# A change to a kernel

A Trainium2 kernel in raw Bass. Each change is traced through the code before it is run; then its result is given, and at the end why.

## The inputs

From the reference program:

~~~python
D_MODEL = 1024
BATCH = 1
SEQ = 512
DEPTH = 2
N_A_LAYERS = DEPTH // 2
N_B_LAYERS = DEPTH - N_A_LAYERS
EPS = 1e-6
A_HEADS = 8
A_DK = 128
A_DV = 256
A_QK_W = A_HEADS * A_DK
A_V_W = A_HEADS * A_DV
A_CONV_CH = 2 * A_QK_W + A_V_W
A_IN_W = A_CONV_CH + A_V_W + 2 * A_HEADS
CONV_W = 4
CHUNK = 64
B_Q_HEADS = 32
B_KV_HEADS = 4
B_GROUP = B_Q_HEADS // B_KV_HEADS
B_HD = 64
B_W = B_Q_HEADS * B_HD
B_KV_W = B_KV_HEADS * B_HD
WINDOW = 128
BLOCK = 128
N_BUCKETS = 32
MAX_DIST = 128
DEPTH_2 = 1
N_META = 16
D_MIX = D_MODEL
M_HEADS = 4
M_HEAD_DIM = (D_MIX // 2) // M_HEADS
M_WIDTH = M_HEADS * M_HEAD_DIM
F_HEADS = 8
F_HEAD_DIM = (D_MIX - M_WIDTH) // F_HEADS
F_WIDTH = F_HEADS * F_HEAD_DIM
Q_BLOCK = 128
PROJ_SIZES = (M_WIDTH, M_WIDTH, M_WIDTH, M_WIDTH, M_HEADS, M_HEADS, F_WIDTH, F_WIDTH, F_WIDTH, F_HEADS)
PROJ_DIM = 4 * M_WIDTH + 2 * M_HEADS + 3 * F_WIDTH + F_HEADS
PEER_HEADS = 8
N_KEYS = 128
N_EXPERTS = N_KEYS * N_KEYS
PEER_TOPK = 16
PEER_QDIM = 256
def setup_inputs(seed=0):
    out = dict(first_inputs(seed))
    for name, value in second_inputs(seed + 1).items():
        if name != "x":
            out[name + "_2"] = value
    return out
def setup_inputs(seed=0):
    import zlib
    import numpy as np
    out = dict(_drawn_inputs(seed))
    spreads = {}
    factors = {'a_norm': 2.738,
     'a_o_gain': 4.501,
     'kv_norm': 8.0,
     'k_gain': 8.0,
     'b_norm': 8.0,
     'b_q_gain': 8.0,
     'b_sinks': 64.0,
     'norm_mix_2': 20.936,
     'b_igate_2': 64.0,
     'm_out_norm_2': 64.0,
     'f_q_norm_2': 51.681,
     'f_k_norm_2': 55.971,
     'norm_ffn_2': 64.0,
     'conv_qk_2': 5.828,
     'peer_u_2': 2.865}
    for name, (base, spread) in spreads.items():
        noise = np.random.default_rng([zlib.crc32(name.encode()), seed]).standard_normal(out[name].shape)
        drawn = base * np.exp(spread * noise) if base else spread * noise
        out[name] = __import__('jax').numpy.asarray(drawn.astype(out[name].dtype))
    for name, factor in factors.items():
        out[name] = (out[name] * factor).astype(out[name].dtype)
    return out
~~~

## The kernel

This version passes the check below. Parts that the changes do not touch are left out, as marked.

~~~python
from contextlib import ExitStack, contextmanager, nullcontext
import numpy as np
import concourse.bass as bass
from concourse import mybir
F32 = mybir.dt.float32
U32 = mybir.dt.uint32
F32R = mybir.dt.float32r
ACT = mybir.ActivationFunctionType
ALU = mybir.AluOpType
AX = mybir.AxisListType
P = 128
D = 1024
KD = D // P
T = 512
TT = T // P
EPS = 1e-6
NEG = -1e30
HA, DK, DV = 8, 128, 256
QKV_TILES = (2 * HA * DK + HA * DV) // P
# ... lines 20 to 26 left out
C_IDENT, C_ROW, C_MHALF = 0, 128, 256
C_KEPT = C_MHALF + 1
C_ONES, C_HALVES, C_LE, C_LEVEL = 0, 128, 256, 384
# ... lines 30 to 33 left out
C_COLUMN = C_FLIP + P
C_HEADS = C_COLUMN + HA * HA
C_EARLY = C_HEADS + 2 * HB - 2
R_SEL, R_BUCKET, R_WINDOW = 0, 8 * P, 8 * P + 384
# ... lines 38 to 42 left out
V_ALOG, V_DT, V_BI = 44, 45, 46
V_WIDTH = 47
def shape_constants():
    kept, c = np.zeros((P, C_KEPT), np.float32), np.zeros((P, C_EARLY), np.float32)
# ... lines 47 to 71 left out
class Chain:
    def __init__(self, eng, sem, base=0):
        self.eng, self.sem, self.base, self.n = eng, sem, base, 0
    def __call__(self, ins):
        ins.then_inc(self.sem, 1)
        self.n += 1
        self.eng.wait_ge(self.sem, self.base + self.n)
class Marks:
    def __init__(self, eng, sem):
        self.eng, self.sem, self.n = eng, sem, 0
# ... lines 82 to 88 left out
    def __init__(self, nc, stack):
        self.nc, self.stack = nc, stack
# ... lines 91 to 94 left out
    def together(self):
        with ExitStack() as ctx:
            self.shared = ctx, ctx.enter_context(self.nc.Block())
            yield
            self.shared = None
    def stage(self):
        return ExitStack() if self.shared is None else nullcontext(self.shared[0])
    def open_block(self, ctx):
        return ctx.enter_context(self.nc.Block()) if self.shared is None else self.shared[1]
def sb(nc, ctx, name, shape, dt=F32, side=None):
    return ctx.enter_context(nc.sbuf_tensor(name, shape, dt, side=side))
def sb_parts(nc, ctx, name, shape, side=None):
    return [sb(nc, ctx, f"{name}_{part}", shape, F32R, side) for part in ("hi", "lo")]
def matmul_parts(nc, out, lhs, rhs, start, stop):
    nc.tensor.matmul(out, lhs[0], rhs[0], start=start, stop=False)
    nc.tensor.matmul(out, lhs[0], rhs[1], start=False, stop=False)
    return nc.tensor.matmul(out, lhs[1], rhs[0], start=False, stop=stop)
def rounded_view(nc, name, shape, offset):
    return nc.alloc_sbuf_tensor_at(name, shape, F32R, offset=offset)
def banks(nc, ctx, name, n):
    return [ctx.enter_context(nc.psum_tensor(f"{name}{i}", [P, 512], F32)) for i in range(n)]
def stage_load(nc, core, a):
    loaded = nc.alloc_semaphore("loaded")
# ... lines 118 to 130 left out
        def _(dve):
            nc.vector.memset(core.eps[:, 0:1], EPS)
            nc.vector.memset(core.eps[:, 1:2], 64 * EPS)
def stage_norm(nc, core, tag, tiles, gain, h_t, natural=None, whole=None):
    sem = lambda n: nc.alloc_semaphore(f"{tag}_{n}")
    squared, meaned, rooted, scaled, turned, stored, hi_ready, split, own_squared = map(sem, (
        "squared", "meaned", "rooted", "scaled", "turned", "stored", "hi_ready", "split", "vector_squared"))
# ... lines 138 to 143 left out
        ring = sb(nc, ctx, f"{tag}_full", [P, 2, 4 * P]) if whole is None else None
        own_junk = (ring[:, :, :] if whole is None else whole[:, 0:2, :]).rearrange("p a t -> p (a t)")
        ps = banks(nc, ctx, f"{tag}_ps", 4)
        block = core.open_block(ctx)
# ... lines 148 to 178 left out
        def _(pool):
            for i, (x, rows, _c) in enumerate(tiles):
                pool.wait_ge(meaned, i + 1)
                nc.gpsimd.tensor_tensor(ss[0:rows, 2, i:i + 1], ss[0:rows, 1, i:i + 1],
                                        core.c[0:rows, C_MHALF:C_MHALF + 1], ALU.pow).then_inc(rooted, 1)
# ... lines 184 to 232 left out
    def __init__(self, w, kt, n0=None, chunks=None, groups=None):
        self.view, self.n0, self.groups, self.parts = w_view(w, kt), n0, groups, kt // 4
        self.k, self.n = (KD, 256) if groups is None else (4, 512)
        self.chunks = chunks if groups is None else len(groups) * self.parts
# ... lines 237 to 245 left out
        self.raw, self.raw_at = [], []
# ... lines 247 to 249 left out
        self.loaded = [nc.alloc_semaphore(f"weights_loaded{b}") for b in range(2)]
        self.plan, self.at, self.filled = plan, -1, 0
    def order(self, sp, w, c, b):
        sp.dma_start(w.shaped(self.raw[b]), w.source(c)).then_inc(self.loaded[b], 16)
# ... lines 254 to 261 left out
class Split:
    POOL = 512
    def __init__(self, nc, core, ctx, tag, shared_opening=False):
        self.nc, self.ring, self.w = nc, core.ring, core.ring.take()
        self.base = self.ring.filled
        self.after = self.ring.plan[self.ring.at + 1] if self.ring.at + 1 < len(self.ring.plan) else None
        self.hi, self.lo = ([sb(nc, ctx, f"{tag}_w_{part}{b}", [P, 2048], F32R) for b in range(2)] for part in ("hi", "lo"))
        self.hi_ready, self.ready = nc.alloc_semaphore(f"{tag}_w_hi"), nc.alloc_semaphore(f"{tag}_w_split")
        self.opened, self.opened_hi = (nc.alloc_semaphore(f"{tag}_w_opened"), nc.alloc_semaphore(f"{tag}_w_opened_hi")) if shared_opening else (None, None)
    def parts(self, b):
        return self.w.shaped(self.hi[b]), self.w.shaped(self.lo[b])
# ... lines 273 to 299 left out
        rest = slice(self.POOL, 2048)
# ... lines 301 to 306 left out
        def one(b, cols=slice(0, 2048)):
# ... lines 308 to 324 left out
def products_t(nc, pe, split, h_t, spans, ps, done, free):
    ns = len(spans)
    split.wait_opened(pe)
    with pe.Fori(0, split.w.chunks // 2) as i:
        for b in range(2):
            pe.wait_ge(split.ready, 2 * i + b + 1)
            hi, lo = split.parts(b)
# ... lines 332 to 339 left out
def stage_proj_t(nc, core, tag, h_t, out, spans):
    done, free = (nc.alloc_semaphore(f"{tag}_{n}") for n in ("product", "bank_free"))
    ns = len(spans)
    with core.stage() as ctx:
        split = Split(nc, core, ctx, tag, shared_opening=True)
        pairs = split.w.chunks // 2
        ps = banks(nc, ctx, f"{tag}_ps", 4)
        block = core.open_block(ctx)
        @block.sync
        def _(sp):
            split.loads(sp)
        @block.gpsimd
        def _(pool):
            split.split_lo(pool)
        @block.tensor
        def _(pe):
            products_t(nc, pe, split, h_t, spans, ps, done, free)
# ... lines 357 to 376 left out
def stage_proj_conv(nc, core, tag, h_t, taps, out, spans, width, shared_opening=True):
    done, free, conved, step, zeroed, activated = (
        nc.alloc_semaphore(f"{tag}_{n}") for n in ("product", "bank_free", "conved", "conv_step", "zeroed", "activated"))
    ns = len(spans)
    with core.stage() as ctx:
        split = Split(nc, core, ctx, tag, shared_opening)
        pairs = split.w.chunks // 2
        xp = sb(nc, ctx, f"{tag}_xp", [P, 2, 3 + width])
        y = sb(nc, ctx, f"{tag}_y", [P, 2, width])
        ps = banks(nc, ctx, f"{tag}_ps", 4)
        block = core.open_block(ctx)
        @block.sync
        def _(sp):
            split.loads(sp)
        @block.gpsimd
        def _(pool):
            split.split_lo(pool)
        @block.tensor
        def _(pe):
            products_t(nc, pe, split, h_t, spans, ps, done, free)
        @block.scalar
        def _(act):
            def tiles(i, last):
                for j in range(4):
                    for si, (c0, cw) in enumerate(spans):
                        u = j * ns + si
                        act.wait_ge(done, i * 4 * ns + u + 1)
                        if si == 0:
                            act.wait_ge(conved, i * 4 + j + 1)
                        nc.scalar.activation(xp[:, j % 2, 3 + c0:3 + c0 + cw], ps[u % 4][:, 0:cw], ACT.Copy).then_inc(free, 1)
                    if j % 2 and not last:
                        split.split_hi(act, i + 1, j // 2)
                    act.wait_ge(conved, i * 4 + j + 3)
                    nc.scalar.activation(out[:, bass.ds(i * 4 + j, 1), :], y[:, j % 2:j % 2 + 1, :], ACT.Silu).then_inc(activated, 1)
# ... lines 411 to 416 left out
            act.wait_ge(zeroed, 1)
# ... lines 418 to 422 left out
        def _(dve):
            dve.sem_inc(conved, 2)
            dve.sem_inc(activated, 2)
            if shared_opening:
                split.open_vector(dve)
            nc.vector.memset(xp[:, :, 0:3], 0.0).then_inc(zeroed, 1)
            with dve.Fori(0, pairs) as i:
                for j in range(4):
                    tap = lambda k: taps[:, bass.ds(i * 4 + j, 1), k]
                    row, to = xp[:, j % 2, :], y[:, j % 2, :]
                    dve.wait_ge(free, 4 + i * 4 * ns + (j + 1) * ns)
                    dve.wait_ge(activated, i * 4 + j + 1)
                    nc.vector.tensor_scalar(to, row[:, 3:3 + width], tap(3), None, ALU.mult).then_inc(step, 1)
                    for k in range(3):
                        dve.wait_ge(step, i * 12 + j * 3 + k + 1)
                        last = nc.vector.scalar_tensor_tensor(to, row[:, k:k + width], tap(k), to, ALU.mult, ALU.add)
# ... lines 439 to 572 stand in the diff
     turned, turn_copied, kdec_ready, t_scaled, w_ready, w_copied, vnew_ready, vnew_copied, out_ready, out_read, s_ready,
     step, adj_ready) = map(sem, (
        "rowcast", "exp_g", "decayed", "gramed", "masked", "weighted", "qk_ready", "qdec_ready", "level_ready", "x_ready", "x_copied",
        "mx_ready", "m_ready", "turned", "turn_copied", "kdec_ready", "t_scaled", "w_ready", "w_copied", "vnew_ready", "vnew_copied",
        "out_ready", "out_read", "s_ready", "step", "adjusted"))
    ident = core.c[:, C_IDENT:C_IDENT + P]
    q_t = lambda h: qk_in[:, h, :]
    k_t = lambda h: qk_in[:, HA + h, :]
    v_t = lambda h, j: v[:, 2 * h + j, :]
# ... lines 582 to 584 left out
    def halves(ap, n):
        b = 1 << n
        parts = ap.rearrange("p (a two b) -> p a two b", two=2, b=b)
# ... lines 588 to 590 left out
    with core.stage() as ctx:
# ... lines 592 to 594 left out
        tb, tbg, kn, kd, wt, qd, qk, eg = (two(n) for n in ("tb", "tbg", "kn", "kd", "wt", "qd", "qk", "eg"))
        vn, vnew, st, junk = two("vn", TT * DV), two("vnew", DV), two("st", DV), two("junk", DV)
        ba, bb, bc, bd = (banks(nc, ctx, f"dc_p{n}", 2) for n in "abcd")
        block = core.open_block(ctx)
        @block.tensor
        def _(pe):
            def turn(h, n):
# ... lines 602 to 606 left out
                src = k_t(h) if n == 0 else v_t(h, n - 1)
# ... lines 608 to 803 left out
    core = Core(nc, stack)
    core.c = core.keep("consts", [P, C_KEPT])
    core.v = core.keep("v128_sb", [P, V_WIDTH])
    core.x = core.keep("x_sb", [P, TT, D])
    core.eps = core.keep("eps_sb", [P, 2])
    core.ring = Ring(nc, core, weights_plan(a))
    return core
def open_early(nc, core, ctx):
    core.e = sb(nc, ctx, "early_consts", [P, C_EARLY])
    core.r = sb(nc, ctx, "c32_sb", [32, R_KEPT])
    core.ta = sb(nc, ctx, "taps_a_sb", [P, QKV_TILES, 4])
    core.tm = sb(nc, ctx, "taps_m_sb", [P, 2 * HM, 4])
def products_n(nc, pe, w, split, h_t, tiles, ps, c, free, done, spent, finished=None, h_ready=None):
# ... lines 817 to 821 left out
    hi, lo = split.parts(c % 2)
    for i, (rows, col) in enumerate(tiles):
# ... lines 824 to 848 left out
def stage_proj_n(nc, core, tag, h_t, tiles, engine, emit, whole=None, beside=None):
    product, taken, spent, h_hi, h_split = (nc.alloc_semaphore(f"{tag}_{n}") for n in ("product", "taken", "spent", "h_hi", "h_split"))
    nt = len(tiles)
    with core.stage() as ctx:
        split = Split(nc, core, ctx, tag, shared_opening=whole is None)
# ... lines 854 to 856 left out
        ps = banks(nc, ctx, f"{tag}_ps", 8)
        block = core.open_block(ctx)
        @block.sync
        def _(sp):
            split.loads(sp)
        @block.gpsimd
        def _(pool):
            split.split_lo(pool)
# ... lines 865 to 885 left out
        def split_hi(eng):
            for c in range(0 if whole is not None else 1 if beside is None else 2, w.chunks):
                if c >= 2:
                    wait_spent(eng, w, c - 2, nt, product, spent)
                split.split_hi(eng, c // 2, c % 2)
# ... lines 891 to 917 left out
def add_to_x(nc, core, width=512):
# ... lines 919 to 923 left out
    sem = lambda n: nc.alloc_semaphore(f"do_{n}")
    gain_loaded, spent, h_hi, h_split = map(sem, ("gain_loaded", "spent", "h_hi", "h_split"))
    meaned, rooted, product, gated, normed, mixed, step, turned, taken = map(
        sem, ("meaned", "rooted", "product", "gated", "normed", "mixed", "step", "turned", "taken"))
    with core.stage() as ctx:
        split = Split(nc, core, ctx, "do")
        h_t = sb_parts(nc, ctx, "do_h", [P, KD, T])
        rstd = sb(nc, ctx, "do_rstd", [P, 2, TT * HA])
        sil = sb(nc, ctx, "do_sil", [P, 2, 512])
        on = sb(nc, ctx, "do_on", [P, 2, 512])
        gb = sb(nc, ctx, "do_gain", [P, DV])
        ps, pt = banks(nc, ctx, "do_ps", 6), banks(nc, ctx, "do_pt", 2)
        block = core.open_block(ctx)
# ... lines 937 to 939 left out
        def _(sp):
            sp.dma_start(gb[:, :], gain.partition_broadcast(P)).then_inc(gain_loaded, 16)
            split.loads(sp)
# ... lines 943 to 962 left out
        def _(pool):
            pool.wait_ge(meaned, 1)
            nc.gpsimd.tensor_tensor(rstd[:, 1, :], rstd[:, 0, :], core.c[:, C_MHALF:C_MHALF + 1].to_broadcast([P, TT * HA]),
                                    ALU.pow).then_inc(rooted, 1)
            split.split_lo(pool)
# ... lines 968 to 1006 left out
    sem = lambda n: nc.alloc_semaphore(f"sk_{n}")
    squared, step, meaned, rooted, normed, turned, taken, gained = map(
        sem, ("squared", "step", "meaned", "rooted", "normed", "turned", "taken", "gained"))
    flipped, kept = map(sem, ("flipped", "kept"))
    KW = KVB * HD
    with core.stage() as ctx:
        sq = sb(nc, ctx, "sk_sq", [P, TT, KW])
# ... lines 1014 to 1016 left out
        ps = banks(nc, ctx, "sk_ps", 4)
        pv = ps[0:2]
        flip = core.e[:, C_FLIP:C_FLIP + P]
        block = core.open_block(ctx)
        @block.scalar
        def _(act):
            nc.scalar.activation(sq[:, :, :], kv[:, :, 0:KW], ACT.Square).then_inc(squared, 1)
            for n in range(2):
                act.wait_ge(flipped, n + 1)
                nc.scalar.activation(kv[:, 2 * n:2 * n + 2, KW:2 * KW], pv[n][:, :].rearrange("p (i d) -> p i d", i=2), ACT.Copy).then_inc(kept, 1)
        @block.gpsimd
        def _(pool):
            pool.wait_ge(meaned, 1)
            nc.gpsimd.tensor_tensor(r[:, 2, :], r[:, 1, :], core.c[:, C_MHALF:C_MHALF + 1].to_broadcast([P, TT * KVB]),
                                    ALU.pow).then_inc(rooted, 1)
# ... lines 1032 to 1060 left out
def stage_head_scale(nc, core, tag, q_t, tiles, cols, out, bank=None):
    sem = lambda n: nc.alloc_semaphore(f"{tag}_{n}")
    squared, summed, rooted, inverted = map(sem, ("squared", "summed", "rooted", "inverted"))
    w = len(cols) * 2 * tiles
    with core.stage() as ctx:
        sq = sb(nc, ctx, f"{tag}_sq", [P, 2, T])
        rt = sb(nc, ctx, f"{tag}_rt", [P, w])
        ps = banks(nc, ctx, f"{tag}_ps", 1)[0] if bank is None else bank
        block = core.open_block(ctx)
# ... lines 1070 to 1086 left out
        def _(dve):
            dve.wait_ge(rooted, 1)
            nc.vector.reciprocal(out.rearrange("p i h -> p (i h)"), rt[:, :]).then_inc(inverted, 1)
    return inverted
class Bias:
    def __init__(self, nc, core):
        self.nc, self.core = nc, core
        self.loaded, self.product, self.masked, self.stored = (
            nc.alloc_semaphore(f"rb_{n}") for n in ("loaded", "product", "masked", "stored"))
# ... lines 1096 to 1102 left out
            def _(sp):
                sp.dma_start(rb[:, :], rel_bias).then_inc(self.loaded, 16)
                sp.dma_start(buckets[:, :], tables[:, R_KEPT:R_WIDTH]).then_inc(self.loaded, 16)
                sp.wait_ge(self.masked, 1)
                sp.dma_start(scratch, row[:, :]).then_inc(self.stored, 16)
            @block.tensor
            def _(pe):
                pe.wait_ge(self.loaded, 32)
                nc.tensor.matmul(ps[0:HB, 0:384], rb[:, :], buckets[:, 0:384], start=True, stop=True).then_inc(self.product, 1)
            @block.vector
            def _(dve):
                dve.wait_ge(self.product, 1)
                nc.vector.tensor_tensor(row[:, :], ps[0:HB, 0:384], buckets[:, 384:768], ALU.add).then_inc(self.masked, 1)
# ... lines 1116 to 1133 left out
    def sums(self, pe, bank):
        for n in range(HB // 2):
            pe.wait_ge(self.squared, n + 1)
            at = C_HEADS + HB - 2 - 2 * n
            self.nc.tensor.matmul(bank[0:HB, :], self.core.e[:, at:at + HB], self.sq[:, n % 2, :], start=n == 0, stop=n == HB // 2 - 1).then_inc(self.summed, 1)
    def root(self, act, bank):
        act.wait_ge(self.summed, HB // 2)
        self.nc.scalar.activation(self.rt[:, :], bank[0:HB, :], ACT.Sqrt, bias=self.core.eps[0:HB, 1:2]).then_inc(self.rooted, 1)
    def invert(self, dve):
        dve.wait_ge(self.rooted, 1)
        self.nc.vector.reciprocal(self.rt[:, :], self.rt[:, :]).then_inc(self.inverted, 1)
# ... lines 1145 to 1152 left out
def stage_window_attention(nc, core, q_t, k_t, kv, rq, table, scratch, bias, sinks, z):
# ... lines 1154 to 1160 left out
    with core.stage() as ctx:
# ... lines 1162 to 1173 left out
        def _(sp):
            table.load(sp, scratch, bias, bias_landed)
            sp.dma_start(snk[:, :], sinks.partition_broadcast(P)).then_inc(loaded, 16)
# ... lines 1177 to 1222 left out
        def _(act):
            def exp(u):
                w = last_of(U[u][0])
                act.wait_ge(shifted, u + 1)
                for e in range(4):
                    last = nc.scalar.activation(lg[:, u % 2, e, 0:w], lg[:, u % 2, e, 0:w], ACT.Exp,
                                                bias=col(u, 2, slice(e, e + 1)), accum_out=col(u, 4, slice(e, e + 1)))
# ... lines 1230 to 1248 left out
        def _(dve):
# ... lines 1250 to 1286 left out
            for u in range(len(U)):
# ... lines 1288 to 1295 left out
                inverse = own.mark(nc.vector.reciprocal(col(u, 7), col(u, 6)))
# ... lines 1297 to 1300 left out
                nc.vector.tensor_tensor(tmp[:, u % 2, :].rearrange("p (e d) -> p e d", e=4), po[u % 2][:, 0:256].rearrange("p (e d) -> p e d", e=4),
                                        sm[:, u % 3, 7, :].unsqueeze(2).to_broadcast([P, 4, HD]), ALU.mult).then_inc(weighted, 1)
        @block.gpsimd
        def _(pool):
            for u, (n, g) in enumerate(U):
                pool.wait_ge(weighted, u + 1)
                zz = z[:, n, g * 256:(g + 1) * 256]
                nc.gpsimd.tensor_tensor(zz, zz, tmp[:, u % 2, :], ALU.mult).then_inc(gated, 1)
def stage_turn(nc, core, tag, src, n, out):
    turned, taken = [nc.alloc_semaphore(f"{tag}_turned{i}") for i in range(2)], [nc.alloc_semaphore(f"{tag}_taken{i}") for i in range(2)]
    with core.stage() as ctx:
# ... lines 1312 to 1322 left out
        def _(act):
            for k in range(0, n, 2):
                act.wait_ge(turned[0], k // 2 + 1)
                nc.scalar.activation(out[:, k, :], ps[k % 4][:, :], ACT.Copy).then_inc(taken[0], 1)
        @block.vector
        def _(dve):
            for k in range(1, n, 2):
                dve.wait_ge(turned[1], k // 2 + 1)
                nc.vector.tensor_copy(out[:, k, :], ps[k % 4][:, :]).then_inc(taken[1], 1)
def delta_block(nc, core, a):
    with ExitStack() as ctx:
        qk = sb(nc, ctx, "qk_t", [P, 2 * HA, T])
        with ExitStack() as c2:
            hw = sb(nc, c2, "h_t", [P, KD, T])
            c3 = c2.enter_context(ExitStack())
            h = sb_parts(nc, c3, "h_t", [P, KD, T], side="right")
            v = sb(nc, c2, "v_t", [P, 2 * HA, T])
            rows = sb(nc, c2, "gate_rows", [8, 2, T])
# ... lines 1341 to 1354 stand in the diff
            stage_delta_out(nc, core, hw, o, ss[:, :, :], a["a_o_gain"], qk)
        stage_proj_n(nc, core, "oa", None, X_COLS, "vector", add_to_x(nc, core), whole=qk)
def window_block(nc, core, a, scratch):
    silu_to = lambda dst: (lambda c, i, product: nc.scalar.activation(dst[:, i, c * 512:(c + 1) * 512], product, ACT.Silu))
    with ExitStack() as ctx:
        q_t = sb(nc, ctx, "q_t", [P, HB * HD // P, T])
        with ExitStack() as c2:
            z = sb(nc, c2, "z", [P, TT, HB * HD])
            kv = sb(nc, c2, "kv", [P, TT, 2 * KVB * HD])
            k_t = sb(nc, c2, "k_t", [P, KVB, T])
# ... lines 1365 to 1377 left out
            with ExitStack() as c3:
                bias = sb(nc, c3, "bias", [P, HB, 256])
# ... lines 1380 to 1385 left out
def stage_mix_gates(nc, core, h_t, w, mrow, acol, emcol, negc):
    sem = lambda n: nc.alloc_semaphore(f"mg_{n}")
    zeroed, loaded, product, vstep, astep, turned, cast, cast_taken, split = map(
        sem, ("zeroed", "loaded", "product", "vector_step", "scalar_step", "turned", "cast", "cast_taken", "weights_split"))
    G = GATE_COLS
    with core.stage() as ctx:
        wg = sb(nc, ctx, "mg_w", [P, KD, G])
        wp = sb_parts(nc, ctx, "mg_wp", [P, KD, G])
# ... lines 1394 to 1401 left out
        wv = w_view(w, KD)
        @block.sync
        def _(sp):
            sp.wait_ge(zeroed, 1)
            for dst, src, n in ((0, MI, HM), (32, MF, HM), (64, FF, HF)):
                with nc.allow_non_contiguous_dma("a few gate columns"):
                    sp.dma_start(wg[:, :, dst:dst + n], wv[:, :, src:src + n]).then_inc(loaded, 16)
        @block.tensor
        def _(pe):
            pe.wait_ge(split, 2)
            for half in range(2):
                for k in range(KD):
                    cols = slice(half * HALF2, (half + 1) * HALF2)
# ... lines 1415 to 1465 left out
def stage_mlstm(nc, core, qk, v, mrow, acol, nd):
    sem = lambda n: nc.alloc_semaphore(f"ml_{n}")
# ... lines 1468 to 1527 left out
        def _(pool):
            for h in range(HM):
                for j in range(1, N):
                    pool.wait_ge(expd, h * N + j + 1)
                    nc.gpsimd.tensor_tensor(e(h, j, 0, P), e(h, j, 0, P), core.e[:, C_LE:C_LE + P], ALU.mult).then_inc(masked, 1)
# ... lines 1533 to 1548 left out
    def root(self, pool):
        pool.wait_ge(self.meaned, 1)
        self.nc.gpsimd.tensor_tensor(self.r[:, 5, :], self.r[:, 4, :], self.core.c[:, C_MHALF:C_MHALF + 1].to_broadcast([P, TT * HM]),
                                     ALU.pow).then_inc(self.rooted, 1)
# ... lines 1553 to 1596 left out
        def root(u):
            act.wait_ge(self.summed, u + 1)
            nc.scalar.activation(self.rt[:, u, :], self.ps[u % B][:, 0:HALF2], ACT.Sqrt, bias=self.core.eps[:, 0:1], scale=1.0 / DF).then_inc(self.rooted, 1)
# ... lines 1600 to 1626 left out
def stage_forgetting_attention(nc, core, qk, v, rq, negc, y, beside):
# ... lines 1628 to 1633 left out
    with core.stage() as ctx:
# ... lines 1635 to 1647 left out
        def _(sp):
            out.load(sp)
        @block.gpsimd
        def _(pool):
            out.root(pool)
# ... lines 1653 to 1730 left out
        def _(dve):
# ... lines 1732 to 1768 left out
            for u, (h, i) in enumerate(U):
# ... lines 1770 to 1773 left out
                inverse = own.mark(nc.vector.reciprocal(col(u, 3), col(u, 2)))
# ... lines 1775 to 1778 left out
                stage, at = divmod(u - OUT_FROM, OUT_EVERY)
# ... lines 1780 to 1784 left out
def mixers(nc, core, a):
    meta_loaded = nc.alloc_semaphore("meta_loaded")
    with ExitStack() as outer:
# ... lines 1788 to 1790 left out
        with ExitStack() as ctx:
# ... lines 1792 to 1801 left out
            with ExitStack() as c3:
# ... lines 1803 to 1805 left out
                    def _(sp):
                        sp.dma_start(xm[:, :], a["meta"]).then_inc(meta_loaded, 16)
                        sp.wait_ge(meta_loaded, 16)
                    @block.vector
                    def _(dve):
                        nc.vector.memset(vm[:, :, :, DM:DM + 1], 1.0)
                        nc.vector.memset(core.one[:, :], 1.0)
# ... lines 1813 to 1821 left out
                stage_proj_n(nc, core, "po", h, [(P, META + i * P) for i in range(TT)], "scalar",
                             lambda c, i, product: nc.scalar.activation(so[:, i, :], product, ACT.Sigmoid))
                negc = sb(nc, c2, "negc", [P, HF, T2])
                stage_mix_gates(nc, core, h, a["w_in_2"], mrow, acol, emcol, negc)
            nd = sb(nc, ctx, "nd", [P, TT, HM, DM + 1])
            stage_mlstm(nc, core, mqk, vm, mrow, acol, nd)
            with core.together():
                stage_forgetting_attention(nc, core, fqk, vf, rq, negc, y, (nd, emcol[:, :, :], so, a["m_out_norm_2"], y))
        y_t = sb(nc, outer, "y_t", [P, KD, T])
        stage_turn(nc, core, "t2", y, KD, y_t)
        stage_proj_n(nc, core, "o2", None, X_COLS, "vector", add_to_x(nc, core), whole=y_t)
def weights_plan(a):
# ... lines 1834 to 1840 stand in the diff
        Weights(w2, KD, MQ, 4), Weights(w2, KD, FQ, 4), Weights(w2, KD, groups=[MV, FV]), Weights(w2, KD, groups=[MO]),
        Weights(a["w_out_2"], KD, groups=wide(0, 2)), Weights(a["peer_query"], KD, 0, 8),
    ]
class Query:
    STEPS = 2 * PH
    def __init__(self, nc, core, ctx, h, scores, keys, q):
        self.nc, self.ring, self.w, self.h, self.scores = nc, core.ring, core.ring.take(), h, scores
        self.base = self.ring.filled
        self.keys_loaded, self.product, self.copied, self.scored, self.kept = (
            nc.alloc_semaphore(f"qu_{n}") for n in ("keys_loaded", "product", "copied", "scored", "kept"))
# ... lines 1851 to 1854 left out
    def loads(self, sp, keys):
        sp.dma_start(self.keys, keys).then_inc(self.keys_loaded, 16)
        for n in range(2, self.STEPS):
            sp.wait_ge(self.product, 2 * n - 2)
            self.ring.order(sp, self.w, n % PH, n % 2)
    def queries(self, pe, n, parts=range(2)):
# ... lines 1861 to 1863 left out
        pe.wait_ge(self.ring.loaded[n % 2], 16 * (self.base + n // 2) + 16)
        for j in parts:
# ... lines 1866 to 1870 left out
            last.then_inc(self.product, 1)
    def dots(self, pe, n):
# ... lines 1873 to 1876 left out
        for m, tile in enumerate(self.tiles(n)):
            if n or m == 2:
                pe.wait_ge(self.kept, self.kepts(n, m))
# ... lines 1880 to 1887 left out
    def copy_queries(self, act, n, parts=range(2)):
        width = len(self.tiles(n)) * P
        for j in parts:
            act.wait_ge(self.product, 2 * n + j + 1)
# ... lines 1892 to 1901 left out
class TopK:
# ... lines 1903 to 1906 left out
    def __init__(self, nc, core, ctx, scores, ids, gate, chosen):
        self.nc, self.core, self.scores, self.ids, self.gate, self.chosen = nc, core, scores, ids, gate, chosen
        self.step, self.shifted, self.expd, self.ids_ready, self.gated = (
            nc.alloc_semaphore(f"tk_{n}") for n in ("step", "shifted", "expd", "ids_ready", "gated"))
# ... lines 1911 to 2425 left out
~~~

## The check

Each version is built for the chip and then run in the instruction-level simulator with its race detector on. The run must end, and the outputs must be finite and agree with the reference within bounds. A version can fail by a data race, a semaphore race, a deadlock, NaN or inf, wrong values, a read of memory that it has not written, or a refusal by the build. The simulator fills memory that was never written with NaN and refuses most reads of bytes that still belong to an earlier tile. The race detector takes semaphore waits and drains, with what follows from them, as order. Queue order serves between TensorE's matmuls and transposes, except in the row-tile case below; on another engine it does not order a compute instruction's write after an earlier compute instruction's read, whatever the distance. It also counts as data races, when nothing orders them, two engines on one PSUM bank and 32-partition quadrant, reads included; two matmuls from different row tiles of one tiling mode into one bank and quadrant; and two Pool instructions in which different Q7 cores both read or both write the same 16 partitions, the cores being counted from each operand's start partition. A wait on an engine's compute instruction covers its earlier compute instructions. Most reads of SBUF or PSUM bytes last written under another tensor's name are refused, padding included.

## Change 1, to the kernel above

~~~diff
--- before.py
+++ after.py
@@ -439,134 +439,235 @@
                         if k < 2:
                             last.then_inc(step, 1)
                     last.then_inc(conved, 1)
-class UnitRows:
-    def __init__(self, nc, core, ctx, qk):
-        self.nc, self.core, self.qk = nc, core, qk
-        self.inverse = sb(nc, ctx, "ur_inverse", [HA, 2, T], side="right")
-        self.squared, self.summed, self.rooted, self.inverted, self.cast, self.scaled = (
-            nc.alloc_semaphore(f"ur_{n}") for n in ("squared", "summed", "rooted", "inverted", "cast", "scaled"))
-    def sums(self, sq):
-        nc, core = self.nc, self.core
-        with core.stage() as ctx:
-            ps = banks(nc, ctx, "ur_sums", 2)
-            block = core.open_block(ctx)
-            @block.scalar
-            def _(act):
-                for n in range(2 * HA):
-                    if n >= 2:
-                        act.wait_ge(self.summed, n - 1)
-                    nc.scalar.activation(sq[:, n % 2, :], self.qk[:, n, :], ACT.Square).then_inc(self.squared, 1)
-                for kind in range(2):
-                    act.wait_ge(self.summed, HA * (kind + 1))
-                    nc.scalar.activation(self.inverse[:, kind, :], ps[kind][0:HA, :], ACT.Sqrt, bias=core.eps[0:HA, 0:1]).then_inc(self.rooted, 1)
-            @block.tensor
-            def _(pe):
-                for n in range(2 * HA):
-                    kind, h = divmod(n, HA)
-                    pe.wait_ge(self.squared, n + 1)
-                    nc.tensor.matmul(ps[kind][0:HA, :], core.e[:, C_COLUMN + h * HA:C_COLUMN + (h + 1) * HA], sq[:, n % 2, :],
-                                     start=(h == 0), stop=(h == HA - 1)).then_inc(self.summed, 1)
-            @block.vector
-            def _(dve):
-                for kind in range(2):
-                    dve.wait_ge(self.rooted, kind + 1)
-                    nc.vector.reciprocal(self.inverse[:, kind, :], self.inverse[:, kind, :]).then_inc(self.inverted, 1)
-    def scale(self):
-        nc, core = self.nc, self.core
-        with core.stage() as ctx:
-            ps = banks(nc, ctx, "ur_cast", 4)
-            block = core.open_block(ctx)
-            @block.tensor
-            def _(pe):
-                pe.wait_ge(self.inverted, 2)
-                for n in range(2 * HA):
-                    kind, h = divmod(n, HA)
-                    if n >= 4:
-                        pe.wait_ge(self.scaled, n - 3)
-                    nc.tensor.matmul(ps[n % 4][:, :], core.r[0:HA, R_SEL + h * P:R_SEL + (h + 1) * P], self.inverse[:, kind, :],
-                                     start=True, stop=True).then_inc(self.cast, 1)
-            @block.vector
-            def _(dve):
-                for n in range(2 * HA):
-                    dve.wait_ge(self.cast, n + 1)
-                    nc.vector.scalar_tensor_tensor(self.qk[:, n, :], self.qk[:, n, :], DK ** -0.5 if n < HA else 1.0, ps[n % 4][:, :],
-                                                   ALU.mult, ALU.mult).then_inc(self.scaled, 1)
 GATE_COLS = 72
 def split_small(nc, dve, w, parts, split):
     nc.vector.tensor_copy(parts[0][:, :, :], w[:, :, :]).then_inc(split, 1)
     dve.wait_ge(split, 1)
     nc.vector.tensor_tensor(parts[1][:, :, :], w[:, :, :], parts[0][:, :, :].bitcast(F32), ALU.subtract).then_inc(split, 1)
-def stage_delta_gates(nc, core, h_t, w, rows, cols):
-    sem = lambda n: nc.alloc_semaphore(f"dg_{n}")
-    loaded, zeroed, product, vdone, adone, turned, split = map(sem, (
-        "loaded", "zeroed", "product", "vector_step", "scalar_step", "turned", "weights_split"))
+SUM_LAG, CAST_FROM = 3, 13
+def stage_delta_in(nc, core, h_t, w, taps, qk, v, rows, cols):
+    sem = lambda n: nc.alloc_semaphore(f"pd_{n}")
+    product, kept, conved, step, zeroed, activated, opened, opened_hi, opened_rest, hi_ready, split_ready = map(sem, (
+        "product", "kept", "conved", "conv_step", "zeroed", "activated", "opened", "opened_hi", "opened_rest", "hi_ready", "split_ready"))
+    squared, summed, rooted, inverted, cast, scaled = map(sem, ("squared", "summed", "rooted", "inverted", "cast", "scaled"))
+    g_zeroed, g_loaded, g_split, g_product, vdone, adone, turned = map(sem, (
+        "gates_zeroed", "gates_loaded", "gates_split", "gates_product", "gates_vector", "gates_scalar", "gates_turned"))
+    NT, NU = QKV_TILES, 2 * HA
+    out = lambda t: qk[:, t, :] if t < NU else v[:, t - NU, :]
+    t_, more, sq = v[:, 10:14, :], v[0:8, 8:10, :], v[:, 14:16, :]
+    A = slice(32, 40)
+    inverse = lambda kind: v[0:HA, 13 + 2 * kind, :]
     with core.stage() as ctx:
-        wg = sb(nc, ctx, "dg_w", [P, KD, GATE_COLS])
-        wp = sb_parts(nc, ctx, "dg_wp", [P, KD, GATE_COLS])
-        t = sb(nc, ctx, "dg_t", [P, 4, T])
-        more = sb(nc, ctx, "dg_more", [8, 2, T])
-        ea = sb(nc, ctx, "dg_ea", [P, 1])
-        ps = banks(nc, ctx, "dg_ps", 2)
+        split = Split(nc, core, ctx, "pd")
+        chunks, opening = split.w.chunks, split.POOL
+        xp = sb(nc, ctx, "pd_xp", [P, 2, 3 + T])
+        y = sb(nc, ctx, "pd_y", [P, 2, T])
+        wg = sb(nc, ctx, "pd_gates", [P, KD, GATE_COLS])
+        wp = sb_parts(nc, ctx, "pd_gates", [P, KD, GATE_COLS])
+        ea = sb(nc, ctx, "pd_ea", [P, 1])
+        ps = banks(nc, ctx, "pd_ps", 4)
+        sums = banks(nc, ctx, "pd_sums", 2)
+        spread = banks(nc, ctx, "pd_spread", 1)[0]
+        gates = banks(nc, ctx, "pd_gates_ps", 1)[0]
         block = core.open_block(ctx)
         wv = w_view(w, KD)
         ab = QKV_TILES * P + HA * DV
-        A = slice(32, 40)
+        chunk_at = lambda t: (t + 1) // 2 + 1 if t % 2 and (t + 1) // 2 + 1 < chunks else None
         @block.sync
         def _(sp):
-            sp.wait_ge(zeroed, 1)
-            sp.dma_start(wg[:, :, 0:8], wv[:, :, ab:ab + 8]).then_inc(loaded, 16)
-            sp.dma_start(wg[:, :, 32:40], wv[:, :, ab + 8:ab + 16]).then_inc(loaded, 16)
+            sp.wait_ge(g_zeroed, 1)
+            sp.dma_start(wg[:, :, 0:8], wv[:, :, ab:ab + 8]).then_inc(g_loaded, 16)
+            sp.dma_start(wg[:, :, 32:40], wv[:, :, ab + 8:ab + 16]).then_inc(g_loaded, 16)
+            for c in range(2, chunks):
+                if c == 2:
+                    sp.wait_ge(opened, 2)
+                    sp.wait_ge(opened_rest, 1)
+                else:
+                    sp.wait_ge(split_ready, c - 2)
+                core.ring.order(sp, split.w, c, c % 2)
+            for b in range(2):
+                sp.wait_ge(split_ready, chunks - 2 + b)
+                core.ring.order(sp, split.after, b, b)
+        @block.gpsimd
+        def _(pool):
+            pool.wait_ge(opened_hi, 1)
+            nc.gpsimd.tensor_tensor(split.lo[0][:, 0:opening], core.ring.raw[0][:, 0:opening], split.hi[0][:, 0:opening].bitcast(F32),
+                                    ALU.subtract).then_inc(opened_rest, 1)
         @block.tensor
         def _(pe):
-            pe.wait_ge(split, 2)
-            for k in range(KD):
-                last = matmul_parts(nc, ps[0][0:GATE_COLS, :], (wp[0][:, k, :], wp[1][:, k, :]), (h_t[0][:, k, :], h_t[1][:, k, :]),
-                                    k == 0, k == KD - 1)
-            last.then_inc(product, 1)
-            pe.wait_ge(vdone, 11)
-            pe.wait_ge(adone, 6)
-            for kind in range(4):
-                src = rows[0:8, kind, :] if kind < 2 else more[:, kind - 2, :]
-                for i in range(TT):
-                    last = nc.tensor.transpose(ps[1][:, (kind * TT + i) * 8:(kind * TT + i) * 8 + 8],
-                                               src[:, i * P:(i + 1) * P], core.c[0:8, C_IDENT:C_IDENT + 8])
-            last.then_inc(turned, 1)
+            def project(t):
+                c, j = divmod(t, 2)
+                if c == 0:
+                    pe.wait_ge(opened, 2)
+                    pe.wait_ge(opened_rest, 1)
+                else:
+                    pe.wait_ge(split_ready, c)
+                if t >= 4:
+                    pe.wait_ge(kept, t - 3)
+                hi, lo = split.parts(c % 2)
+                for k in range(KD):
+                    last = matmul_parts(nc, ps[t % 4][:, :], (hi[:, k, j * P:(j + 1) * P], lo[:, k, j * P:(j + 1) * P]),
+                                        (h_t[0][:, k, :], h_t[1][:, k, :]), k == 0, k == KD - 1)
+                last.then_inc(product, 1)
+            def sum_up(n):
+                kind, h = divmod(n, HA)
+                pe.wait_ge(squared, n + 1)
+                nc.tensor.matmul(sums[kind][0:HA, :], core.e[:, C_COLUMN + h * HA:C_COLUMN + (h + 1) * HA], sq[:, n % 2, :],
+                                 start=(h == 0), stop=(h == HA - 1)).then_inc(summed, 1)
+            def cast_row(n):
+                kind, h = divmod(n, HA)
+                pe.wait_ge(inverted, kind + 1)
+                if n:
+                    pe.wait_ge(scaled, n)
+                nc.tensor.matmul(spread[:, :], core.r[0:HA, R_SEL + h * P:R_SEL + (h + 1) * P], inverse(kind),
+                                 start=True, stop=True).then_inc(cast, 1)
+            def gate_products():
+                pe.wait_ge(g_split, 2)
+                for k in range(KD):
+                    last = matmul_parts(nc, gates[0:GATE_COLS, :], (wp[0][:, k, :], wp[1][:, k, :]), (h_t[0][:, k, :], h_t[1][:, k, :]),
+                                        k == 0, k == KD - 1)
+                last.then_inc(g_product, 1)
+            def turn_gates():
+                pe.wait_ge(vdone, 11)
+                pe.wait_ge(adone, 6)
+                for kind in range(4):
+                    src = rows[0:8, kind, :] if kind < 2 else more[:, kind - 2, :]
+                    for i in range(TT):
+                        last = nc.tensor.transpose(gates[:, (kind * TT + i) * 8:(kind * TT + i) * 8 + 8],
+                                                   src[:, i * P:(i + 1) * P], core.c[0:8, C_IDENT:C_IDENT + 8])
+                last.then_inc(turned, 1)
+            for t in range(NT):
+                project(t)
+                if t == 2:
+                    gate_products()
+                if 0 <= t - SUM_LAG < NU:
+                    sum_up(t - SUM_LAG)
+                if 0 <= t - CAST_FROM < NU:
+                    cast_row(t - CAST_FROM)
+                if t == 17:
+                    turn_gates()
         @block.scalar
         def _(act):
+            def finish(t):
+                act.wait_ge(conved, t + 1)
+                if t == NU + 8:
+                    act.wait_ge(turned, 1)
+                if t == NT - 1:
+                    act.wait_ge(scaled, NU)
+                nc.scalar.activation(out(t), y[:, t % 2, :], ACT.Silu).then_inc(activated, 1)
+                if t < NU:
+                    act.wait_ge(activated, t + 1)
+                    if t >= 2:
+                        act.wait_ge(summed, t - 1)
+                    nc.scalar.activation(sq[:, t % 2, :], out(t), ACT.Square).then_inc(squared, 1)
+            def root(kind):
+                act.wait_ge(summed, HA * (kind + 1))
+                nc.scalar.activation(inverse(kind), sums[kind][0:HA, :], ACT.Sqrt, bias=core.eps[0:HA, 0:1]).then_inc(rooted, 1)
+            def split_hi(c):
+                act.wait_ge(core.ring.loaded[c % 2], 16 * (split.base + c // 2) + 16)
+                nc.scalar.activation(split.hi[c % 2][:, :], core.ring.raw[c % 2][:, :], ACT.Copy).then_inc(hi_ready, 1)
+            act.wait_ge(core.ring.loaded[0], 16 * split.base + 16)
+            nc.scalar.activation(split.hi[0][:, 0:opening], core.ring.raw[0][:, 0:opening], ACT.Copy).then_inc(opened_hi, 1)
+            split_hi(1)
             nc.scalar.activation(ea[A, :], core.v[A, V_ALOG:V_ALOG + 1], ACT.Exp).then_inc(adone, 1)
-            act.wait_ge(vdone, 2)
-            nc.scalar.activation(t[A, 1, :], t[A, 1, :], ACT.Exp, scale=-1.0).then_inc(adone, 1)
-            act.wait_ge(adone, 2)
-            nc.scalar.activation(t[A, 1, :], t[A, 1, :], ACT.Ln, bias=1.0).then_inc(adone, 1)
-            act.wait_ge(vdone, 9)
-            nc.scalar.activation(more[:, 0, :], rows[0:8, 0, :], ACT.Exp).then_inc(adone, 1)
-            act.wait_ge(vdone, 10)
-            nc.scalar.activation(more[:, 1, :], more[:, 1, :], ACT.Exp).then_inc(adone, 1)
-            act.wait_ge(product, 1)
-            nc.scalar.activation(rows[0:8, 1, :], ps[0][0:8, :], ACT.Sigmoid).then_inc(adone, 1)
+            act.wait_ge(zeroed, 1)
+            for t in range(NT):
+                act.wait_ge(product, t + 1)
+                if t >= 2:
+                    act.wait_ge(conved, t - 1)
+                nc.scalar.activation(xp[:, t % 2, 3:3 + T], ps[t % 4][:, :], ACT.Copy).then_inc(kept, 1)
+                if chunk_at(t) is not None:
+                    split_hi(chunk_at(t))
+                if t:
+                    finish(t - 1)
+                if t == 6:
+                    act.wait_ge(g_product, 1)
+                    nc.scalar.activation(rows[0:8, 1, :], gates[0:8, :], ACT.Sigmoid).then_inc(adone, 1)
+                    act.wait_ge(vdone, 2)
+                    nc.scalar.activation(t_[A, 1, :], t_[A, 1, :], ACT.Exp, scale=-1.0).then_inc(adone, 1)
+                    act.wait_ge(adone, 3)
+                    nc.scalar.activation(t_[A, 1, :], t_[A, 1, :], ACT.Ln, bias=1.0).then_inc(adone, 1)
+                if t == 13:
+                    act.wait_ge(vdone, 9)
+                    nc.scalar.activation(more[:, 0, :], rows[0:8, 0, :], ACT.Exp).then_inc(adone, 1)
+                    act.wait_ge(vdone, 10)
+                    nc.scalar.activation(more[:, 1, :], more[:, 1, :], ACT.Exp).then_inc(adone, 1)
+                if t == HA - 1 + SUM_LAG + 1:
+                    root(0)
+                if t == NU - 1 + SUM_LAG + 1:
+                    root(1)
+            finish(NT - 1)
         @block.vector
         def _(dve):
-            nc.vector.memset(wg[:, :, :], 0.0).then_inc(zeroed, 1)
-            dve.wait_ge(loaded, 32)
-            split_small(nc, dve, wg, wp, split)
-            then = Chain(dve, vdone)
-            dve.wait_ge(product, 1)
-            then(nc.vector.tensor_scalar(t[A, 0, :], ps[0][A, :], core.v[A, V_DT:V_DT + 1], None, ALU.add))
-            then(nc.vector.scalar_tensor_tensor(t[A, 1, :], t[A, 0, :], -1.0, t[A, 0, :], ALU.mult, ALU.max))
-            dve.wait_ge(adone, 3)
-            then(nc.vector.scalar_tensor_tensor(t[A, 2, :], t[A, 0, :], 0.0, t[A, 1, :], ALU.max, ALU.add))
-            then(nc.vector.tensor_scalar(t[A, 0, :], t[A, 2, :], ea[A, 0:1], -1.0, ALU.mult, ALU.mult))
-            for i in range(TT):
-                c = slice(i * P, (i + 1) * P)
-                then(nc.vector.tensor_tensor_scan(t[A, 3, c], core.e[A, C_ONES:C_ONES + P], t[A, 0, c], 0.0, ALU.mult, ALU.add))
-            then(nc.vector.tensor_copy(rows[0:8, 0, :], t[A, 3, :]))
-            g = rows[0:8, 0, :].rearrange("p (i c) -> p i c", i=TT)
-            then(nc.vector.tensor_tensor(more[:, 1, :].rearrange("p (i c) -> p i c", i=TT),
-                                         g[:, :, P - 1:P].to_broadcast([8, TT, P]), g, ALU.subtract))
-            dve.wait_ge(adone, 6)
-            then(nc.vector.tensor_tensor(more[:, 0, :], more[:, 0, :], rows[0:8, 1, :], ALU.mult))
-            dve.wait_ge(turned, 1)
-            nc.vector.tensor_copy(cols[:, :, :, :], ps[1][:, 0:4 * TT * 8].rearrange("p (a i h) -> p a i h", a=4, i=TT))
+            then_gate, then_tap = Chain(dve, vdone), Chain(dve, step)
+            def convolve(t):
+                tap = lambda k: taps[:, t, k:k + 1]
+                row, to = xp[:, t % 2, :], y[:, t % 2, :]
+                dve.wait_ge(kept, t + 1)
+                if t >= 2:
+                    dve.wait_ge(activated, t - 1)
+                then_tap(nc.vector.tensor_scalar(to, row[:, 3:3 + T], tap(3), None, ALU.mult))
+                for k in range(2):
+                    then_tap(nc.vector.scalar_tensor_tensor(to, row[:, k:k + T], tap(k), to, ALU.mult, ALU.add))
+                nc.vector.scalar_tensor_tensor(to, row[:, 2:2 + T], tap(2), to, ALU.mult, ALU.add).then_inc(conved, 1)
+            def split_lo(c):
+                dve.wait_ge(hi_ready, c)
+                nc.vector.tensor_tensor(split.lo[c % 2][:, :], core.ring.raw[c % 2][:, :], split.hi[c % 2][:, :].bitcast(F32),
+                                        ALU.subtract).then_inc(split_ready, 1)
+            def invert(kind):
+                dve.wait_ge(rooted, kind + 1)
+                nc.vector.reciprocal(inverse(kind), inverse(kind)).then_inc(inverted, 1)
+            def scale(n):
+                dve.wait_ge(cast, n + 1)
+                nc.vector.scalar_tensor_tensor(qk[:, n, :], qk[:, n, :], DK ** -0.5 if n < HA else 1.0, spread[:, :],
+                                               ALU.mult, ALU.mult).then_inc(scaled, 1)
+            def gate_slopes():
+                dve.wait_ge(g_product, 1)
+                then_gate(nc.vector.tensor_scalar(t_[A, 0, :], gates[A, :], core.v[A, V_DT:V_DT + 1], None, ALU.add))
+                then_gate(nc.vector.scalar_tensor_tensor(t_[A, 1, :], t_[A, 0, :], -1.0, t_[A, 0, :], ALU.mult, ALU.max))
+            def gate_sums():
+                dve.wait_ge(adone, 4)
+                then_gate(nc.vector.scalar_tensor_tensor(t_[A, 2, :], t_[A, 0, :], 0.0, t_[A, 1, :], ALU.max, ALU.add))
+                then_gate(nc.vector.tensor_scalar(t_[A, 0, :], t_[A, 2, :], ea[A, 0:1], -1.0, ALU.mult, ALU.mult))
+                for i in range(TT):
+                    c = slice(i * P, (i + 1) * P)
+                    then_gate(nc.vector.tensor_tensor_scan(t_[A, 3, c], core.e[A, C_ONES:C_ONES + P], t_[A, 0, c], 0.0, ALU.mult, ALU.add))
+                then_gate(nc.vector.tensor_copy(rows[0:8, 0, :], t_[A, 3, :]))
+                g = rows[0:8, 0, :].rearrange("p (i c) -> p i c", i=TT)
+                then_gate(nc.vector.tensor_tensor(more[:, 1, :].rearrange("p (i c) -> p i c", i=TT),
+                                                  g[:, :, P - 1:P].to_broadcast([8, TT, P]), g, ALU.subtract))
+            rest = slice(opening, 2048)
+            nc.vector.memset(wg[:, :, :], 0.0).then_inc(g_zeroed, 1)
+            dve.wait_ge(core.ring.loaded[0], 16 * split.base + 16)
+            nc.vector.tensor_copy(split.hi[0][:, rest], core.ring.raw[0][:, rest]).then_inc(opened, 1)
+            dve.wait_ge(opened, 1)
+            nc.vector.tensor_tensor(split.lo[0][:, rest], core.ring.raw[0][:, rest], split.hi[0][:, rest].bitcast(F32),
+                                    ALU.subtract).then_inc(opened, 1)
+            nc.vector.memset(xp[:, :, 0:3], 0.0).then_inc(zeroed, 1)
+            split_lo(1)
+            for t in range(NT):
+                convolve(t)
+                if chunk_at(t) is not None:
+                    split_lo(chunk_at(t))
+                if t == 0:
+                    dve.wait_ge(g_loaded, 32)
+                    split_small(nc, dve, wg, wp, g_split)
+                if t == 4:
+                    gate_slopes()
+                if t == 8:
+                    gate_sums()
+                if t == 14:
+                    dve.wait_ge(adone, 6)
+                    then_gate(nc.vector.tensor_tensor(more[:, 0, :], more[:, 0, :], rows[0:8, 1, :], ALU.mult))
+                if t == HA + SUM_LAG + 1:
+                    invert(0)
+                if t == NU + SUM_LAG + 1:
+                    invert(1)
+                if 0 <= t - CAST_FROM - 1 < NU:
+                    scale(t - CAST_FROM - 1)
+                if t == 20:
+                    dve.wait_ge(turned, 1)
+                    nc.vector.tensor_copy(cols[:, :, :, :], gates[:, 0:4 * TT * 8].rearrange("p (a i h) -> p a i h", a=4, i=TT))
 def stage_delta_chunks(nc, core, qk_in, v, rows, cols, ss):
     sem = lambda n: nc.alloc_semaphore(f"dc_{n}")
     (rowcast, exp_g, decayed, gramed, masked, weighted, qk_ready, qdec_ready, level_ready, x_ready, x_copied, mx_ready, m_ready,
@@ -1341,14 +1442,7 @@
             cols = sb(nc, c2, "gate_cols", [P, 4, TT, HA])
             ss = sb(nc, c2, "o_squares", [P, TT, HA])
             stage_norm(nc, core, "na", x_tiles(core), V_ANORM, h, whole=hw)
-            stage_proj_conv(nc, core, "pa", h, core.ta[:, 0:2 * HA, :], qk, [(0, T)], T)
-            unit = UnitRows(nc, core, c3, qk)
-            with core.together():
-                unit.sums(v[:, 2 * HA - 2:2 * HA, :])
-                stage_proj_conv(nc, core, "pv", h, core.ta[:, 2 * HA:, :], v, [(0, T)], T, shared_opening=False)
-            with core.together():
-                unit.scale()
-                stage_delta_gates(nc, core, h, a["a_w_in"], rows, cols)
+            stage_delta_in(nc, core, h, a["a_w_in"], core.ta, qk, v, rows, cols)
             c3.close()
             stage_delta_chunks(nc, core, qk, v, rows, cols, ss)
             o = v[:, :, :].rearrange("p (h j) (a d) -> p h (j a) d", j=2, a=2)
@@ -1834,7 +1928,7 @@
     wi, w2 = a["a_w_in"], a["w_in_2"]
     wide = lambda n0, n: [n0 + 512 * g for g in range(n)]
     return [
-        Weights(wi, KD, 0, 2 * HA * P // 256), Weights(wi, KD, 2 * HA * P, 2 * HA * P // 256),
+        Weights(wi, KD, 0, QKV_TILES * P // 256),
         Weights(wi, KD, groups=wide(QKV_TILES * P, 4)), Weights(a["a_w_out"], HA * DV // P, groups=wide(0, 2)),
         Weights(a["w_kv"], KD, groups=[0]), Weights(a["b_w_in"], KD, 0, HB * HD // 256),
         Weights(a["b_w_in"], KD, groups=wide(HB * HD, 4)), Weights(a["b_w_out"], HB * HD // P, groups=wide(0, 2)),
~~~

### Trace

1. Hunks in order.
   - `UnitRows`, `stage_delta_gates` and three stage calls go.
   - `stage_delta_in` runs 32 tiles `t` in one block: projection (`ps`, 4 banks), convolution (`xp`, `y`), squares and sums (`sums`, 2 banks), casts (`spread`), gates (`gates`). It has 24 semaphores of its own and the ring buffers `raw`, `hi`, `lo`.
   - Scratch lives in `v`: `more` = v[0:8, 8:10], `t_` = v 10..13, `sq` = v 14..15, `inverse(0)` = v[0:8, 13], `inverse(1)` = v[0:8, 15].
   - `delta_block` makes one call.
   - `weights_plan` merges two 8-chunk entries into one of 16 chunks.

2. Plan and PSUM. `QKV_TILES` is 32, so 32·128/256 = 16 chunks from column 0. Tile t uses chunk t//2, half t%2; v starts at tile 16, column 2048, as the old second entry did. Banks number 4+2+1+1 = 8, which fills PSUM. The maintenance of `ring.filled` is left out; `split.base` is taken just after `take()`, as in the other stages.

3. Opening. ACT writes `hi[0]` columns 0:512 (`opened_hi`) and Pool the matching `lo` (`opened_rest`). DVE writes columns 512:2048 of `hi`, waits `opened` 1, then writes `lo`, giving `opened` 2. PE waits for both semaphores, and so does SP before chunk 2 refills `raw[0]`. All 2048 columns are covered, and Pool's operands are SBUF only.

4. Chunk ring. `chunk_at(1)`=2, `chunk_at(3)`=3, `chunk_at(27)`=15; t=29 would give 16, refused by `< chunks`. Can `split_hi(2)` at ACT t=1 overwrite `hi[0]` under PE? ACT has waited `product` 2, so tiles 0 and 1 are finished, and they follow Pool's and DVE's reads. DVE at t=1 has waited `kept` 2, which follows the same product, before overwriting `lo[0]`. In the middle, chunk 9 at t=15 replaces chunk 7, used by tiles 14 and 15, and `product` 16 covers them. `split_lo(c)` waits `hi_ready` c, the c-th increment, and raises `split_ready` to c. SP waits `split_ready` c−2 before reusing `raw`; the following weights wait for 14 and 15, the last readers of raw 0 and 1.

5. Convolution. `project(t)` waits `kept` t−3, which is the copy of tile t−4 out of the same bank. ACT writes `xp[t%2]` after `conved` t−1, the end of tile t−2. DVE writes `y[t%2]` after `activated` t−1, the Silu of t−2. DVE reads its own zeros in `xp[:, :, 0:3]` without waiting on `zeroed` itself; ACT waits `zeroed` before its first copy and DVE waits `kept`, so the memset is ordered. The three chained taps each wait on `step`.

6. Squares and sums. `finish(t)` runs at ACT t+1, and `sum_up(n)` at PE n+3. Does ACT at t+1 waiting `summed` t−1 block PE? That count comes from `sum_up(t-2)`, at PE t+1 just after the product ACT already consumed, and its `squared` came from `finish(t-2)` at ACT t−1. No cycle there. The Square waits `activated` t+1 before reading its own Silu's result. `sq[t%2]` is rewritten only after the sum of t−2.

7. Roots. `root(0)` at ACT 11 needs `summed` 8, from PE 10; `invert(0)` at DVE 12; `cast_row(0)` at PE 13. `root(1)` at ACT 19 needs 16, from PE 18; `invert(1)` at DVE 20; `cast_row(8)` at PE 21. `inverse(1)` overlays `sq` slot 1, whose last reader is sum 15, and `summed` 16 covers it. `inverse(0)` is partitions 0:8 of v13, while `t_[A, 3]` is 32:40: disjoint.

8. Casts. `cast_row(n)` at PE 13+n waits `scaled` n, from `scale(n-1)` at DVE 13+n. That DVE trip needs `project(13+n)`, issued before the cast, so the single bank does not deadlock. At n=7, DVE 20 runs `invert(1)` before `scale(6)`; `root(1)` comes from ACT 19, which needs nothing from that cast. The last, `scale(15)`, is at DVE 29. `scale(n)` rewrites `qk` after its Silu and Square, through sum, root, invert and cast.

9. Gates. DVE's memset raises `g_zeroed` first; SP loads both column groups ahead of ring traffic. DVE t=0 splits, PE t=2 multiplies. DVE t=4 reads partitions 32:40 of `gates` while ACT t=6 may read 0:8: different quadrants, so PSUM does not collide. The `adone` counts are ea 1, sigmoid 2, Exp 3, Ln 4, the two `more` Exps 5 and 6; the waits 3, 4, 6 match. The `vdone` counts are slopes 2, sums through 10, product 11. ACT 6 needs DVE 4; DVE 8 needs ACT 6; ACT 13 needs DVE 8; DVE 14 needs ACT 13; PE 17 needs DVE 14. The chain runs forward. The transposes overwrite `gates` after both readers, through `vdone` 11 and `adone` 6, and fill the 128 columns DVE copies at t=20.

10. Scratch in `v` against Silu outputs.
   - Tiles 16..23 write v0..v7, clear of scratch.
   - `finish(24)` writes v8 after `turned`, so PE's reads of `more` are over; v9 to v12 inherit that, since `turned` follows `vdone` 11 and `adone` 6.
   - `finish(29)` writes v13. `inverse(0)` is read by casts 0..7, at PE 20 or before; ACT has waited `product` 31, which covers them.
   - `finish(30)` writes v14 after `sum_up(14)` at PE 17.
   - `finish(31)` writes v15 while `inverse(1)` could still be read by cast 15 at PE 28; `act.wait_ge(scaled, NU)` closes it.

11. Operands. The DVE gate instructions pair `t_[A]`, `gates[A]`, `core.v[A]`, `core.e[A]`, all on 32:40. `more` and `rows` both start at 0. Taps are [P, 1]. `wg` is zeroed throughout before its load. No read of `v` precedes a write under that name.

12. Space, per partition. Stage: split 32768, `xp` 4120, `y` 4096, `wg` 2304, `wp` 4608, `ea` 4 = 47900 bytes. The largest of the replaced stages was 32768+4120+4096, plus `ur_inverse` 4096, = 45080; growth over it is 2820. Resident: x 16384, raw 16384, qk 32768, hw 16384, h 32768, v 32768, rows 4096, cols and squares 640, consts, v128 and eps 1224 = 153416, so 201316 with the stage. Against 212992 (the Trainium skill's SBUF page gives about 208 KiB usable), 11676 bytes remain for the early constants and any hidden allocation. Taps take 640; the widths of `core.e` and `core.r` are left out, so the total cannot be completed. Moving the gate scratch and inverses into `v` keeps growth small, but room stays the open risk.

13. Weighing. No certain fault appears on the printed lines. The riskiest new access is `finish(31)` over `inverse(1)` in v15, closed by the wait for `scaled` 16; the single `spread` bank is closed by `scaled` n. A pass is forecast, with refusal for space the main alternative.

Verdict before the run: it passes the check (chance of passing: 80 in 100).

### Result

The version passed the check. It also gave the right result on a Trainium2 chip.

## Why change 1 passed

A near version failed with a semaphore race:

~~~text
SemaphoreRace: DVE (I-1479) waits for semaphore $118 pd_opened >= 1, which can be met by DVE (I-1477) (incremented it to 1) and also by Pool (I-264) (incremented it to 2): on hardware the wait may pass after either.
~~~

From that version to this one:

~~~diff
--- before.py
+++ after.py
@@ -448,6 +448,6 @@
 def stage_delta_in(nc, core, h_t, w, taps, qk, v, rows, cols):
     sem = lambda n: nc.alloc_semaphore(f"pd_{n}")
-    product, kept, conved, step, zeroed, activated, opened, opened_hi, hi_ready, split_ready = map(sem, (
-        "product", "kept", "conved", "conv_step", "zeroed", "activated", "opened", "opened_hi", "hi_ready", "split_ready"))
+    product, kept, conved, step, zeroed, activated, opened, opened_hi, opened_rest, hi_ready, split_ready = map(sem, (
+        "product", "kept", "conved", "conv_step", "zeroed", "activated", "opened", "opened_hi", "opened_rest", "hi_ready", "split_ready"))
     squared, summed, rooted, inverted, cast, scaled = map(sem, ("squared", "summed", "rooted", "inverted", "cast", "scaled"))
     g_zeroed, g_loaded, g_split, g_product, vdone, adone, turned = map(sem, (
@@ -481,5 +481,6 @@
             for c in range(2, chunks):
                 if c == 2:
-                    sp.wait_ge(opened, 3)
+                    sp.wait_ge(opened, 2)
+                    sp.wait_ge(opened_rest, 1)
                 else:
                     sp.wait_ge(split_ready, c - 2)
@@ -492,5 +493,5 @@
             pool.wait_ge(opened_hi, 1)
             nc.gpsimd.tensor_tensor(split.lo[0][:, 0:opening], core.ring.raw[0][:, 0:opening], split.hi[0][:, 0:opening].bitcast(F32),
-                                    ALU.subtract).then_inc(opened, 1)
+                                    ALU.subtract).then_inc(opened_rest, 1)
         @block.tensor
         def _(pe):
@@ -498,5 +499,6 @@
                 c, j = divmod(t, 2)
                 if c == 0:
-                    pe.wait_ge(opened, 3)
+                    pe.wait_ge(opened, 2)
+                    pe.wait_ge(opened_rest, 1)
                 else:
                     pe.wait_ge(split_ready, c)
~~~

The opening is where the near version broke. ACT and Pool handle columns 0:512 of chunk 0 while DVE handles 512:2048. DVE's second opening instruction reads the `hi` columns that its first has just written, and its guard is `dve.wait_ge(opened, 1)`.

That wait proves the copy finished only if nothing else can raise `opened` to 1. Here Pool ends with `.then_inc(opened_rest, 1)`, so both increments of `opened` are DVE's. PE and SP wait on `opened` 2 and `opened_rest` 1 separately.

In the near version Pool's subtraction also incremented `opened`. Pool waits only for ACT's `opened_hi`, so nothing orders it after DVE's copy. The message names this: DVE's wait for `pd_opened >= 1` can be met by DVE (I-1477) or by Pool (I-264). In the simulated run Pool came second; the other order was not run. If Pool came first, DVE could subtract `hi` values that had not yet landed. The Trainium skill's VectorE page says the DRAIN does not make a same-engine read-after-write safe.

The totals of 3 at PE and SP were not the wait named. The deciding rule comes from the message: an awaited partial count must not be one that either of two unordered increments can meet.

The trace in hindsight. The forecast was right. Step 3 comes nearest the risk: it gives DVE's two increments of `opened` and a separate `opened_rest` for Pool, with PE and SP waiting for both. It never asks whether another engine could satisfy `opened` 1, so the semaphore race is avoided in its description but not argued. Recounted, one claim is false: step 10 says that cast 15 could still read `inverse(1)` when `finish(31)` writes v15. `finish(31)` runs after ACT has waited `product` 32, and tile 31's matmuls follow cast 15 on PE, so that read is already covered, as step 10 itself argues for `inverse(0)`. The space doubt in step 12, which rested on the left-out widths of `core.e` and `core.r`, is settled: the build accepted the kernel. Step 2 left the upkeep of `ring.filled` unseen, and the correct chip result supports it. Step 13 ranked `finish(31)` over `inverse(1)` as riskiest; the `scaled` 16 wait also orders that access, but it was not needed for it.

To carry over. When work that fills one buffer is divided among engines, list every increment of each semaphore and check that an engine waiting on a partial count for its own result cannot be released by another engine's unordered increment. A separate semaphore per producing engine, as with `opened` and `opened_rest`, keeps the counts distinct.
